# A change to a kernel

A Trainium2 kernel in raw Bass. Each change is traced through the code before it is run; then its result is given, and at the end why.

## The inputs

From the reference program:

~~~python
D_MODEL = 1024
BATCH = 1
SEQ = 128
DEPTH = 1
DEC_BATCH = 1
DEC_SEQ = 512
PAST_LEN = 128
GRID_W = 64
N_HEADS = 8
N_KV_HEADS = 2
GROUP = N_HEADS // N_KV_HEADS
HEAD_DIM = 64
ATTN_WIDTH = N_HEADS * HEAD_DIM
KV_WIDTH = N_KV_HEADS * HEAD_DIM
WINDOW = 128
BLOCK = 128
ROPE_THETA = 10000.0
AXIS_DIM = HEAD_DIM // 2
AXIS_FREQS = AXIS_DIM // 2
CONV_CH = D_MODEL - ATTN_WIDTH
CONV_K = 31
CONV_PAD = CONV_K // 2
IN_WIDTH = ATTN_WIDTH + 2 * KV_WIDTH + 2 * CONV_CH
MIX_WIDTH = ATTN_WIDTH + CONV_CH
N_KEYS = 128
N_EXPERTS = N_KEYS * N_KEYS
PEER_HEADS = 8
PEER_QDIM = 256
PEER_HALF = PEER_QDIM // 2
PEER_TOPK = 16
PEER_TOKEN_BLOCK = 128
EPS = 1e-6
kernel_name = "hybrid_dit_swa_conformer_peer_step"
_drawn_inputs = setup_inputs
def setup_inputs(seed: int = 0) -> dict:
    key = jax.random.key(seed)
    ks = jax.random.split(key, 24)
    f = jnp.float32
    n = lambda k, shape, s: jax.random.normal(k, shape, f) * s
    return {
        "x_prompt": n(ks[0], (BATCH, SEQ, D_MODEL), 1.0),
        "x_sample": n(ks[1], (DEC_BATCH, DEC_SEQ, D_MODEL), 1.0),
        "cache_k": n(ks[2], (DEC_BATCH, DEPTH, PAST_LEN, N_KV_HEADS, HEAD_DIM), 1.0),
        "cache_v": n(ks[3], (DEC_BATCH, DEPTH, PAST_LEN, N_KV_HEADS, HEAD_DIM), 1.0),
        "c": n(ks[4], (DEC_BATCH, D_MODEL), 1.0),
        "c_ctx": n(ks[5], (D_MODEL,), 1.0),
        "norm1": 1.0 + n(ks[6], (DEPTH, D_MODEL), 0.01),
        "norm2": 1.0 + n(ks[7], (DEPTH, D_MODEL), 0.01),
        "w_ada": n(ks[8], (DEPTH, D_MODEL, 6 * D_MODEL), 0.5 * D_MODEL ** -0.5),
        "b_ada": n(ks[9], (DEPTH, 6 * D_MODEL), 0.02),
        "w_in": n(ks[10], (DEPTH, D_MODEL, IN_WIDTH), D_MODEL ** -0.5),
        "w_out": n(ks[11], (DEPTH, MIX_WIDTH, D_MODEL), MIX_WIDTH ** -0.5),
        "q_norm": 1.0 + n(ks[12], (DEPTH, HEAD_DIM), 0.01),
        "k_norm": 1.0 + n(ks[13], (DEPTH, HEAD_DIM), 0.01),
        "attn_sink": n(ks[14], (DEPTH, N_HEADS), 0.5),
        "conv_dw": n(ks[15], (DEPTH, CONV_K, CONV_CH), CONV_K ** -0.5),
        "conv_dw_b": n(ks[16], (DEPTH, CONV_CH), 0.02),
        "conv_ln_g": 1.0 + n(ks[17], (DEPTH, CONV_CH), 0.01),
        "conv_ln_b": n(ks[18], (DEPTH, CONV_CH), 0.02),
        "conv_pw": n(ks[19], (DEPTH, CONV_CH, CONV_CH), CONV_CH ** -0.5),
        "peer_wq": n(ks[20], (DEPTH, D_MODEL, PEER_HEADS * PEER_QDIM), D_MODEL ** -0.5),
        "peer_keys": n(ks[21], (DEPTH, PEER_HEADS, 2, N_KEYS, PEER_HALF), PEER_HALF ** -0.5),
        "peer_u": n(ks[22], (DEPTH, N_EXPERTS, D_MODEL), D_MODEL ** -0.5),
        "peer_v": n(ks[23], (DEPTH, N_EXPERTS, D_MODEL), 1.0),
    }
def setup_inputs(seed=0):
    import zlib
    import numpy as np
    out = dict(_drawn_inputs(seed))
    spreads = {}
    factors = {'cache_k': 3.197,
     'cache_v': 11.356,
     'norm1': 5.718,
     'norm2': 11.131,
     'q_norm': 8.0,
     'k_norm': 5.518,
     'attn_sink': 8.0,
     'conv_dw_b': 4.348,
     'conv_ln_g': 36.58,
     'conv_ln_b': 17.754}
    for name, (base, spread) in spreads.items():
        noise = np.random.default_rng([zlib.crc32(name.encode()), seed]).standard_normal(out[name].shape)
        drawn = base * np.exp(spread * noise) if base else spread * noise
        out[name] = __import__('jax').numpy.asarray(drawn.astype(out[name].dtype))
    for name, factor in factors.items():
        out[name] = (out[name] * factor).astype(out[name].dtype)
    return out
~~~

## The kernel

This version passes the check below. Parts that the changes do not touch are left out, as marked.

~~~python
from contextlib import ExitStack
import concourse.bass as bass
from concourse import mybir
F32 = mybir.dt.float32
F32R = mybir.dt.float32r
BF16 = mybir.dt.bfloat16
U32 = mybir.dt.uint32
ACT = mybir.ActivationFunctionType
ALU = mybir.AluOpType
AX_X = mybir.AxisListType.X
P = 128
D = 1024
# ... lines 13 to 15 left out
TILES = N // P
TP = TILES - 1
ORDER = (4, 3, 2, 1, 0)
N_GATHER = 2
N_DENSE = TILES - N_GATHER
ND = N_DENSE * P
HEADS, KV, HD = 8, 2, 64
# ... lines 23 to 28 left out
PH = 8
SB = 2 * PH
TOP = 16
SLOTS = PH * TOP
KEYS = 128
# ... lines 34 to 81 left out
COLS = 32
M_SH1, M_SC1, M_G1, M_SH2, M_SC2, M_G2 = (8 * i for i in range(6))
GSTEPS = SLOTS // 16
NUMBER_STEPS = 2 + len(ID_RUNS)
HEAD_STEPS = 2 * 5 * TILES + len(RUNS) + 5 * TILES + 2
TOP_STEPS = 2 * 5 * TILES + len(RUNS) + 4 * TILES
N_SUMMED = TILES - N_GATHER
GR = 4
GB = 16
JB = 8
STEPS = KEYS // JB
# ... lines 93 to 98 stand in the diff
        if t == TP:
            spans, m0 = [(0, True, TP, 1)], 2
        elif t == 0:
            spans, m0 = [(0, True, 0, 2), (2, False, 0, 1)], 2
        elif t == T_L // P - 1:
            spans, m0 = [(0, False, 0, 1), (1, True, t - 1, 2)], 0
        else:
            spans, m0 = [(0, True, t - 1, 3), (3, False, 0, 1)], 1
        units.append((t, pair, spans, m0, sum(s[3] for s in spans)))
    return units
UNITS = attention_units()
# ... lines 110 to 112 left out
def build(nc, x_in, wblk, vecs, consts, kctx, vctx, keys, table, ublk, vtab, y_out, o_k, o_v):
    ctx = ExitStack()
    with ctx:
        def sb(name, shape, dt=F32):
            return ctx.enter_context(nc.sbuf_tensor(name, shape, dt))
        def sem(name):
            return ctx.enter_context(nc.semaphore(name))
# ... lines 120 to 128 left out
        gw = sb("gw", [P, TILES, SLOTS])
# ... lines 130 to 140 left out
        eT = sb("eT", [P, ND], U32)
        e1T, e2T, gT = (sb(n, [P, ND]) for n in ("e1T", "e2T", "gT"))
        slab = sb("slab", [P, 38400])
        def view(c0, *shape):
            n = 1
            for k in shape:
                n *= k
            flat = slab[:, c0:c0 + n]
            names = "abcd"[:len(shape)]
            if len(shape) == 1:
                return flat
            return flat.rearrange(f"p ({' '.join(names)}) -> p {' '.join(names)}", **dict(zip(names, shape)))
# ... lines 153 to 177 left out
        best, besti = view(21504, TILES, 2, TOP), view(21664, TILES, 2, TOP).bitcast(U32)
        scr = view(25344, 2, TILES, P)
        best_less = view(19776, TILES)
        hit_early, hit_late = view(13824, TILES, N_EARLY, EARLY), view(14624, TILES, CAND, EARLY)
        place_early, place_late = (view(c0, TILES * EARLY * n // 2).bitcast(BF16).rearrange("p (t n k) -> p t n k", t=TILES, n=n)
                                   for c0, n in ((22784, N_EARLY), (23184, CAND)))
        half_early, half_late = view(22784, TILES, EARLY, N_EARLY // 2), view(23184, TILES, EARLY, CAND // 2)
        cand, cand2, eid = view(17824, TILES, CAND), view(18080, TILES, CAND), view(35456, TILES, CAND)
        last_early, last_late = view(35712, N_GATHER, N_EARLY, EARLY), view(36032, N_GATHER, CAND, EARLY)
        half_last_early, half_last_late = view(37312, N_GATHER, EARLY, N_EARLY // 2), view(37472, N_GATHER, EARLY, CAND // 2)
# ... lines 188 to 195 stand in the diff
        rows = view(11264, GR, 2 * D)
        gin = view(33792, 2, NG, QUAD * TG)
        wgt = view(36864, 4, ND)
        slab_at = nc.lookup_mloc(slab).addr
        def split(name, c0, shape):
            return nc.alloc_sbuf_tensor_at(name, shape, F32R, offset=slab_at + 4 * c0)
        whi, uhi, vhi = split("whi", 0, [P, 2, ND]), split("uhi", 768, [P, 2, DC, P]), split("vhi", 3072, [P, 2, D])
# ... lines 203 to 208 stand in the diff
        def bank(b, n=1):
            return psum[:, b:b + n, :].rearrange("p a n -> p (a n)")
        ld_vec = sem("ld_vec"); ld_x = sem("ld_x"); ld_con = sem("ld_con"); ld_sel = sem("ld_sel"); ld_key = sem("ld_key"); cond_zero = sem("cond_zero"); ones_set = sem("ones_set"); cond_set = sem("cond_set")
        mod_set = sem("mod_set"); row_copied = sem("row_copied"); ada_tp = sem("ada_tp"); blk_done = sem("blk_done")
        squares = sem("squares"); sums = sem("sums"); sums_read = sem("sums_read"); inverse = sem("inverse"); root = sem("root"); piled = sem("piled"); x_squared = sem("x_squared")
        scaled = sem("scaled"); h_ready = sem("h_ready"); lin_act = sem("lin_act"); lin_dve = sem("lin_dve"); spread = sem("spread")
        znorm = sem("znorm"); rd_set = sem("rd_set"); root_summed = sem("root_summed"); root_inverse = sem("root_inverse"); rooted = sem("rooted"); rot_done = sem("rot_done"); rot_read = sem("rot_read"); qk_ready = sem("qk_ready"); sc_done = sem("sc_done")
        sc_read = sem("sc_read"); mx_ready = sem("mx_ready"); ex_done = sem("ex_done"); p_ready = sem("p_ready"); tp_done = sem("tp_done")
        tp_read = sem("tp_read"); pv_done = sem("pv_done"); attn_ready = sem("attn_ready"); conv_step = sem("conv_step")
        centred = sem("centred"); yscaled = sem("yscaled"); y_ready = sem("y_ready"); sk_done = sem("sk_done"); sk_read = sem("sk_read")
        slot_summed = sem("slot_summed"); less_set = sem("less_set"); exped = sem("exped"); picked = sem("picked"); found = sem("found"); looked = sem("looked")
        ranked = sem("ranked"); folded = sem("folded"); number_step = sem("number_step"); valued = sem("valued"); valued_early = sem("valued_early"); folded_early = sem("folded_early"); h2_tp = sem("h2_tp"); xg_ready = sem("xg_ready"); shift_laid = sem("shift_laid"); q_scaled = sem("q_scaled"); q_shift = sem("q_shift"); mix_hi = sem("mix_hi"); mix_lo = sem("mix_lo"); out_hi = sem("out_hi"); out_lo = sem("out_lo")
# ... lines 221 to 227 stand in the diff
        summed = sem("summed"); evacuated = sem("evacuated"); fin_tp = sem("fin_tp"); fin_read = sem("fin_read"); stored = sem("stored")
        kv_stored = sem("kv_stored")
        lead_in = [sem(f"lead_in{i}") for i in range(N_LEAD)]
        ring_in = [sem(f"ring_in{i}") for i in range(RING)]
        u_in, v_in, g_in, g_out = ([sem(f"{n}{i}") for i in range(2)] for n in ("u_in", "v_in", "g_in", "g_out"))
        row_in = [sem(f"row_in{i}") for i in range(GR)]
        block = ctx.enter_context(nc.Block())
        def V(col, n=1):
            return vec[:, col:col + n]
        ident = con[:, C_ID:C_ID + P]
        lin, stat = (bank(0, 2), bank(2, 2)), bank(4, 2)
        def g_group(b):
            per = P // TG
            return ORDER[N_GATHER + b // per] * per + b % per
        def token_of(b):
            return g_group(b * 4 // TG) * TG + b * 4 % TG
        def hot_a_split(b):
            return 1 if b % 4 == 3 else 2
        def final_src(k):
            return accs[k][:, 0, :] if k < N_GATHER else rows[:, k - N_GATHER, 0:D]
        @block.sync
        def _(sp):
            def load(blk, n):
                def one(j, i=None):
                    at = blk + j
                    src = wblk[at] if i is None else wblk[bass.ds(i * RING + at, 1)].rearrange("a p c n -> (a p) c n")
                    sp.wait_ge(blk_done, at - RING + 1 if i is None else i * RING + (at - RING + 1))
                    sp.dma_start(ring[:, at % RING], src).then_inc(ring_in[at % RING], 16)
                whole = n // RING
                with sp.Fori(0, whole) as i:
# ... lines 258 to 261 left out
            sp.dma_start(vec[:], vecs).then_inc(ld_vec, 16)
            sp.dma_start(lead[0], wblk[0]).then_inc(lead_in[0], 16)
            sp.dma_start(x[:], x_in).then_inc(ld_x, 16)
            sp.dma_start(con[:, 0:C_ROT], consts[:, 0:C_ROT]).then_inc(ld_sel, 16)
            for j in range(1, N_LEAD):
                sp.dma_start(lead[j], wblk[j]).then_inc(lead_in[j], 16)
            sp.wait_ge(blk_done, ADA_G)
            for at in range(N_LEAD, N_LEAD + RING):
                sp.dma_start(ring[:, at % RING], wblk[at]).then_inc(ring_in[at % RING], 16)
            for dst, src in ((con[:, C_ROT:], consts[:, C_ROT:]), (kc, kctx), (vc, vctx)):
                sp.dma_start(dst, src).then_inc(ld_con, 16)
            load(N_LEAD + RING, S_OUT - N_LEAD - RING)
            sp.dma_start(keyT, keys).then_inc(ld_key, 16)
            load(S_OUT, S_END - S_OUT)
            vv = vtab.rearrange("(i j two) n -> j i (two n)", i=KEYS, two=2)
            def u_pair(b, r):
                sp.dma_start(uraw[:, b].rearrange("p two c n -> p (two c n)"), ublk[r].rearrange("a p n -> (a p) n")).then_inc(u_in[b], 16)
            def v_pair(b, r):
                sp.dma_start(vraw[:, b].rearrange("p two n -> p (two n)"), vv[r].rearrange("a i n -> (a i) n")).then_inc(v_in[b], 16)
            def weights_quad(b, r):
                sp.dma_start(gin[:, b].rearrange("p g m -> p (g m)"), g_dram[r].rearrange("a i g m -> (a i) (g m)")).then_inc(g_in[b], 16)
# ... lines 283 to 298 stand in the diff
            def group_out(b, q0, q1, done):
                sp.dma_start(g_dram[q0:q1, :, g_group(b), :].rearrange("q i m -> i q m"),
                             gbuf[:, b % 2].rearrange("p k t -> p (k t)").rearrange("p (q m) -> p q m", m=QUAD * TG)[:, q0:q1, :]).then_inc(done, 16)
            quads = KEYS // QUAD
# ... lines 303 to 321 stand in the diff
                load_quad(2 * i + 1, 1)
                load_quad(2 * i + 2, 0)
            load_quad(quads - 1, 1, True)
            for k in range(TILES):
                t = ORDER[k]
                sp.wait_ge(fin_read, DC * (k + 1))
                sp.dma_start(y_out[:, :, t * P:(t + 1) * P], x[:, :, t * P:(t + 1) * P]).then_inc(stored, 16)
            sp.wait_ge(stored, 16 * TILES)
        @block.tensor
        def _(pe):
# ... lines 332 to 338 left out
            def ada(seq, b, j0=0, j1=ADA_G):
                for j in range(j0, j1):
                    w = weights(seq + j - j0)
                    for c in range(DC):
                        at = COLS * (c % 4)
                        last = pe.matmul(psum[at:at + COLS, b, j * P:(j + 1) * P], scond[:, c, :], w[:, c, :], start=(c < 4), stop=(c >= DC - 4))
# ... lines 345 to 359 left out
            def linear(dst, w, src, chunks=DC, p0=T_L, fresh=None):
                for c in range(chunks):
                    if fresh is not None:
                        pe.wait_ge(h_ready, fresh + c + 1)
# ... lines 364 to 471 left out
            def score(un):
# ... lines 473 to 475 left out
                for cc in range(2):
# ... lines 477 to 479 left out
                    for at, own, t0, m in spans:
                        for g in range(KV):
                            part = slice(HD * g, HD * g + HD)
# ... lines 483 to 591 left out
            def query_blocks(i, first):
                for j in range(2 if first else 0, RING):
                    pe.wait_ge(lin_act, N_IN + N_PW + j - 1 if first else i * RING + (N_IN + N_PW + j - 1))
# ... lines 595 to 615 left out
            pe.wait_ge(h2_tok, 2 * N_GATHER)
            for k in range(N_DENSE):
                pe.wait_ge(picked, 1)
                pe.wait_ge(dense_looked, 2 * (k + 1))
                pe.wait_ge(slot_summed, 1 + N_SUMMED * (PH - 1))
                pe.transpose(psum[:, k, 0:P], ef[:, N_GATHER + k, :], ident)
                pe.transpose(psum[:, k, P:2 * P], gw[:, N_GATHER + k, :], ident).then_inc(by_slot, 1)
            pe.wait_ge(mod_set, GROUPS1 + 1 + N_MID)
            early = [(n, c, k) for n in range(2) for c in range(DC) for k in range(3)]
            for b in range(ND // 4):
# ... lines 626 to 628 left out
                if b >= 4:
                    pe.wait_ge(g_laid, b - 3)
                for m in range(4):
                    last = pe.matmul(psum[:, 4 + b % 4, m * P:(m + 1) * P], hot_a[:, b % 4, m, :], hot_b[:, b % 4, m, :], start=True, stop=True)
                last.then_inc(g_made, 1)
                if b == ND // 8:
                    pe.wait_ge(slot_set, N_DENSE)
                    pe.wait_ge(hsplit, 2)
                    pe.wait_ge(ulo_set, 2)
                if b >= ND // 8:
                    n, c, k = early[b - ND // 8]
                    w, m = ((uhi[:, n], hhi), (uhi[:, n], hlo), (ulo[:, n], hhi))[k]
                    last = pe.matmul(psum[:, n, 0:ND], w[:, c, :], m[:, c, :], start=(c == 0 and k == 0), stop=(c == DC - 1 and k == 2))
                    if c == DC - 1 and k == 2:
                        last.then_inc(act_done, 1)
            def activations(n, jj):
                b = jj % 2
                pe.wait_ge(uhi_set, n + 1)
                pe.wait_ge(ulo_set, n + 1)
                pe.wait_ge(gel_set, n - 1)
                m_ = 0
                for c in range(DC):
                    for w, m in ((uhi[:, b], hhi), (uhi[:, b], hlo), (ulo[:, jj % 4], hhi)):
                        last = pe.matmul(psum[:, b, 0:ND], w[:, c, :], m[:, c, :], start=(m_ == 0), stop=(m_ == 3 * DC - 1))
                        m_ += 1
                last.then_inc(act_done, 1)
            def outputs(n, jj, start, stop):
                b, r = jj % 2, jj % 4
                for s_ in (whi_set, wlo_set, vhi_set, vlo_set):
                    pe.wait_ge(s_, n + 1)
                for t in range(N_DENSE):
                    part = slice(t * P, (t + 1) * P)
                    for half in range(2):
                        cols = slice(512 * half, 512 * (half + 1))
# ... lines 663 to 674 stand in the diff
                    outputs(i * JB + (jj - 1), jj - 1, False, False)
            outputs(KEYS - 1, JB - 1, False, True)
            for k in range(TILES):
                if k < N_GATHER:
                    pe.wait_ge(summed, k + 1)
                else:
                    pe.wait_ge(evacuated, k - N_GATHER + 1)
                for half in range(2):
                    if k:
                        pe.wait_ge(fin_read, DC * (k - 1) + 4 * half + 4)
                    for c in range(4):
                        last = pe.transpose(psum[:, half, c * P:(c + 1) * P], final_src(k)[:, (4 * half + c) * P:(4 * half + c + 1) * P], ident)
                    last.then_inc(fin_tp, 1)
        @block.scalar
        def _(act):
            def add_shift(half, col, chunks=range(DC)):
                for c in chunks:
                    act.wait_ge(scaled, DC * half + c + 1)
# ... lines 693 to 702 left out
            def copy_rows(done, dst, b):
                act.wait_ge(blk_done, done)
                act.copy(dst, psum[:, b, :]).then_inc(row_copied, 1)
# ... lines 706 to 714 left out
            for b, (kind, c) in enumerate(IN_KINDS):
                act.wait_ge(blk_done, in_done(b))
                src = lin[b % 2][:, 0:N]
                if kind == "v":
                    act.copy(vtok.rearrange("p t n -> p (t n)"), src).then_inc(lin_act, 1)
# ... lines 720 to 804 left out
            def finish_query(j):
                act.wait_ge(blk_done, S_WQ + j + 1)
                act.copy(qshift[:, j, :], lin[j][:, N:N + 2]).then_inc(q_shift, 1)
# ... lines 808 to 816 left out
            act.copy(hhi[:], h[:, :, 0:ND]).then_inc(hsplit, 1)
            def query(b):
# ... lines 819 to 821 left out
                act.copy(q[:, b % RING, :], lin[b % 2][:, 0:N]).then_inc(lin_act, 1)
# ... lines 823 to 849 left out
            for k in range(N_GATHER):
                for half in range(2):
                    act.wait_ge(h2_tp, 2 * k + half + 1)
                    act.copy(h2tok[:, k, 512 * half:512 * (half + 1)], psum[:, 2 * k + half, :]).then_inc(h2_tok, 1)
# ... lines 854 to 857 left out
            weights_of(PH - 1)
            copy_rows(S_ADA3 + 2 * ADA_G, modrow[2][:, 1], 5)
            def u_lead(n, jj, first=False):
                act.wait_ge(u_in[jj // 2 % 2], n * 4 - 4 * (jj % 4) + 16)
                if not (first and jj < 2):
                    act.wait_ge(act_done, n - 1)
                act.copy(uhi[:, jj % 2], uraw[:, jj // 2 % 2, jj % 2]).then_inc(uhi_set, 1)
            act.wait_ge(hsplit, 2)
            for n in range(2):
                u_lead(n, n, True)
            for k in range(N_DENSE):
                t = ORDER[N_GATHER + k]
                act.wait_ge(by_slot, k + 1)
                act.copy(eT[:, t * P:(t + 1) * P], psum[:, k, 0:P]).then_inc(slot_number, 1)
                act.copy(gT[:, t * P:(t + 1) * P], psum[:, k, P:2 * P])
                act.activation(gnT[:, t * P:(t + 1) * P], psum[:, k, P:2 * P], ACT.Copy, scale=-1.0).then_inc(slot_set, 1)
            def distance(b):
                if b % (P // 4) == 0:
                    act.wait_ge(halves_set, b * 4 // P + 1)
                col = token_of(b) + 3
                act.activation(away[:, b % 4, :], con[:, C_IOTA:C_IOTA + KEYS], ACT.Abs, bias=e2T[:, col:col + 1], scale=-1.0).then_inc(away_set, 1)
            def hot_row(b):
                col = token_of(b) + 3
                act.wait_ge(away_set, b + 1)
                if b >= 4:
# ... lines 883 to 888 stand in the diff
            for b in range(2):
                hot_row(b)
            for b in range(ND // 4):
                if b + 3 < ND // 4:
                    distance(b + 3)
                if b + 2 < ND // 4:
                    hot_row(b + 2)
                group, m = divmod(b, TG // 4)
# ... lines 897 to 913 stand in the diff
            def coefficients(n, jj, static=False):
                for e in range(2):
                    at = 2 * (jj % JB) + e
                    act.wait_ge(dots, 2 * n + (e + 1))
                    act.activation(ge[:, at:at + 1], av[:, at:at + 1], ACT.Gelu).then_inc(gelued, 1)
# ... lines 919 to 930 stand in the diff
                coefficients(jj, jj, True)
            with act.Fori(1, STEPS - 1) as i:
                for jj in range(JB):
                    v_lead(i * JB + jj, jj)
                    u_lead(i * JB + (jj + 1), jj + 1)
                    gelu(i * JB + jj, jj)
                    w_lead(i * JB + jj, jj)
                    coefficients(i * JB + jj, jj)
            for jj in range(JB):
                n = KEYS - JB + jj
                v_lead(n, jj)
                if jj + 1 < JB:
                    u_lead(n + 1, jj + 1)
                gelu(n, jj)
                w_lead(n, jj)
                coefficients(n, jj, True)
            for t in range(N_DENSE):
                k = N_GATHER + t
                act.wait_ge(out_done, KEYS)
                act.wait_ge(summed, N_GATHER)
                act.copy(final_src(k), bank(2 + 2 * ORDER[k], 2)).then_inc(evacuated, 1)
        @block.vector
        def _(v):
            steps = [0]
            def step(ins):
                steps[0] += 1
                return ins.then_inc(dve_step, 1)
            def settle():
                v.wait_ge(dve_step, steps[0])
            def read_mod(k, b, n, col):
                v.wait_ge(ada_tp, GROUPS1 - 1 + k)
                bias = V(V_BADA + col, n).unsqueeze(2).broadcast_to([P, n, 2])
                v.tensor_tensor(mod[:, col:col + n, :], psum[:, b, 0:2 * n].rearrange("p (c k) -> p c k", k=2), bias, ALU.add).then_inc(mod_set, 1)
# ... lines 964 to 969 left out
            def inverse_mean(k, r, src, width):
                v.wait_ge(sums, k)
                v.tensor_scalar(r, src, 1.0 / width, EPS, ALU.mult, ALU.add).then_inc(sums_read, 1)
                v.wait_ge(sums_read, k)
                v.reciprocal(r, r).then_inc(inverse, 1)
            def read_pair(g):
# ... lines 976 to 978 left out
                v.tensor_tensor(mod[:, 0:2 * DC, :].rearrange("p (s c) k -> p s c k", s=2)[:, :, pair, :],
                                psum[:, TURN_BANK[g], 2 * ADA_G * g:2 * ADA_G * (g + 1)].rearrange("p (s c k) -> p s c k", s=2, c=2), bias, ALU.add).then_inc(mod_set, 1)
# ... lines 981 to 984 left out
            def rms_scale(half, root_k, chunks=range(DC)):
                v.wait_ge(root, root_k)
                for c in chunks:
                    v.scalar_tensor_tensor(out=h[:, c, 0:T_L], in0=x[:, c, 0:T_L], scalar=gain[:, half, 0, c:c + 1], in1=rb[:, 0:T_L],
                                           op0=ALU.mult, op1=ALU.mult)
                    v.scalar_tensor_tensor(out=h[:, c, T_L:N], in0=x[:, c, T_L:N], scalar=gain[:, half, 1, c:c + 1], in1=rb[:, T_L:N],
                                           op0=ALU.mult, op1=ALU.mult).then_inc(scaled, 1)
            def taps(c, k0, k1):
                for k in range(k0, k1):
# ... lines 994 to 1000 left out
                    else:
                        v.wait_ge(conv_step, TAP_OPS * c + k - 1)
                        ins = v.scalar_tensor_tensor(out=dst, in0=src, scalar=w, in1=dst, op0=ALU.mult, op1=ALU.add)
# ... lines 1004 to 1255 left out
            def tried_numbers(k):
                t = N_GATHER + k
                for hit, place, n in ((hit_early, place_early, N_EARLY), (hit_late, place_late, CAND)):
                    v.tensor_tensor(hit[:, t], place[:, t], eid[:, t, 0:n].unsqueeze(2).broadcast_to([P, n, EARLY]), ALU.mult).then_inc(tried, 1)
            def dense_numbers(k):
                t = N_GATHER + k
                for part, hit in enumerate((hit_early, hit_late)):
                    at = (PH - 1) * TOP + EARLY * part
                    v.wait_ge(tried, 2 * k + part + 1)
                    v.tensor_reduce(ef[:, t, at:at + EARLY], hit[:, t].rearrange("p n k -> p k n"), AX_X, ALU.add).then_inc(dense_looked, 1)
            def u_rest(n, jj):
                v.wait_ge(uhi_set, n + 1)
                v.tensor_tensor(ulo[:, jj % 4], uraw[:, jj // 2 % 2, jj % 2], uhi[:, jj % 2].bitcast(F32), ALU.subtract).then_inc(ulo_set, 1)
            exh = ex.rearrange("p t h k -> p (t h) k")
            v.wait_ge(found, 2 * PH)
            v.wait_ge(number_step, PH * NUMBER_STEPS)
            v.wait_ge(looked, 2 * (PH - 1))
            v.wait_ge(slot_summed, 1 + N_SUMMED * (PH - 1))
            tried_numbers(0)
            v.wait_ge(exped, PH)
            step(v.reciprocal(den[:], den[:]))
            dense_numbers(0)
            tried_numbers(1)
            settle()
            v.tensor_tensor(gw[:].rearrange("p t (h k) -> p (t h) k", h=PH), exh, den[:].unsqueeze(2).broadcast_to([P, TILES * PH, TOP]), ALU.mult)\
                .then_inc(picked, 1)
            dense_numbers(1)
            tried_numbers(2)
            read_mod(2 + N_MID, 6, N_ADA3, M_G2)
            dense_numbers(2)
            for k in range(N_DENSE):
# ... lines 1287 to 1297 stand in the diff
                for b in range(k * P // 4, (k + 1) * P // 4):
                    if b >= 4:
                        v.wait_ge(g_made, b - 3)
                    for m in range(3):
                        col = token_of(b) + m
                        v.tensor_scalar(hot_b[:, b % 4, m, :], con[:, C_IOTA:C_IOTA + KEYS], e2T[:, col:col + 1], gT[:, col:col + 1],
                                        ALU.is_equal, ALU.mult)
                    m0 = hot_a_split(b)
                    col, wide = token_of(b) + m0, [P, 4 - m0, KEYS]
                    v.tensor_tensor(hot_a[:, b % 4, m0:4, :], con[:, C_IOTA:C_IOTA + KEYS].unsqueeze(1).broadcast_to(wide),
                                    e1T[:, col:col + 4 - m0].unsqueeze(2).broadcast_to(wide), ALU.is_equal).then_inc(hot_b_set, 1)
                if k == 0:
                    v.wait_ge(folded_early, PH)
                    v.wait_ge(folded, N_GATHER * PH)
                    for part, half in enumerate((half_last_early, half_last_late)):
                        at = (PH - 1) * TOP + EARLY * part
                        v.tensor_reduce(ef[:, 0:N_GATHER, at:at + EARLY], half, AX_X, ALU.add).then_inc(looked, 1)
                    v.wait_ge(looked, 2 * PH)
                    step(v.tensor_copy(idxu[:, 0:N_GATHER], ef[:, 0:N_GATHER]))
# ... lines 1317 to 1319 left out
            v.wait_ge(h2_tok, 2 * N_GATHER)
            def w_rest(n, jj):
                v.wait_ge(whi_set, n + 1)
                v.wait_ge(w_set, n + 1)
                v.tensor_tensor(wlo[:, jj % 4, :], wgt[:, jj % 4, :], whi[:, jj % 2, :].bitcast(F32), ALU.subtract).then_inc(wlo_set, 1)
            def v_rest(n, jj):
                v.wait_ge(vhi_set, n + 1)
                v.tensor_tensor(vlo[:, jj % 4, :], vraw[:, jj // 2 % 2, jj % 2, :], vhi[:, jj % 2, :].bitcast(F32), ALU.subtract).then_inc(vlo_set, 1)
            def weigh(n, jj):
                v.wait_ge(gel_set, n + 1)
                v.wait_ge(g_in[jj // QUAD], 2 * n - 2 * jj + 16)
                m = jj % QUAD
                wb = wgt[:, jj % 4, :].rearrange("p (g t) -> p g t", t=TG)
                v.tensor_tensor(wb, wb, gin[:, jj // QUAD, :, m * TG:(m + 1) * TG], ALU.mult).then_inc(w_set, 1)
            def dot(n, jj, k, e):
                sl = 2 * jj + e
# ... lines 1336 to 1365 stand in the diff
                    expert_step(GSTEPS, 1, fresh=True)
                with v.Fori(k * GSTEPS + 1, (k + 1) * GSTEPS - k) as i:
                    expert_step(i, k)
            expert_step(STEPS - 1, N_GATHER - 1, False, True)
            v.wait_ge(row_used, N_GATHER * SLOTS)
            for k in range(N_GATHER):
                v.tensor_tensor(accs[k][:, 0, :], accs[k][:, 0, :], accs[k][:, 1, :], ALU.add).then_inc(summed, 1)
            for k in range(TILES):
                t = ORDER[k]
                for c in range(DC):
# ... lines 1376 to 1378 left out
                    v.scalar_tensor_tensor(out=xc, in0=psum[:, c // 4, (c % 4) * P:(c % 4 + 1) * P], scalar=mod[:, M_G2 + c, int(t == TP):int(t == TP) + 1],
                                           in1=xc, op0=ALU.mult, op1=ALU.add).then_inc(fin_read, 1)
        @block.gpsimd
        def _(pool):
            pool.memset(scond[:], 0.0).then_inc(cond_zero, 1)
            pool.memset(ones[:], 1.0).then_inc(ones_set, 1)
            def look_up(i, order, hit_early, hit_late, half_early, half_late):
# ... lines 1386 to 1390 left out
                pool.tensor_scalar(bestf[:, :, 0, :], bestf[:, :, 0, :], float(KEYS), None, ALU.mult).then_inc(number_step, 1)
# ... lines 1392 to 1404 left out
                part = slice(0, len(order))
                each = [P, len(order), N_EARLY, EARLY]
                pool.tensor_tensor(hit_early[:, part], place_early[:, part], eid[:, part, 0:N_EARLY].unsqueeze(3).broadcast_to(each), ALU.mult).then_inc(valued_early, 1)
                for k, t in enumerate(order):
                    pool.tensor_tensor(hit_late[:, t], place_late[:, t], eid[:, t, :].unsqueeze(2).broadcast_to([P, CAND, EARLY]), ALU.mult).then_inc(valued, 1)
                    if t < N_GATHER:
                        pool.wait_ge(valued, i * TILES + (k + 1))
                        pool.tensor_tensor(half_late[:, t].rearrange("p k n -> p n k"), hit_late[:, t, 0:CAND // 2], hit_late[:, t, CAND // 2:CAND], ALU.add).then_inc(folded, 1)
                pool.wait_ge(valued_early, i + 1)
                pool.tensor_tensor(half_early[:, 0:N_GATHER].rearrange("p t k n -> p t n k"), hit_early[:, 0:N_GATHER, 0:N_EARLY // 2],
                                   hit_early[:, 0:N_GATHER, N_EARLY // 2:], ALU.add).then_inc(folded_early, 1)
            pool.wait_ge(hsplit, 1)
            pool.tensor_tensor(hlo[:], h[:, :, 0:ND], hhi[:].bitcast(F32), ALU.subtract).then_inc(hsplit, 1)
# ... lines 1418 to 1421 left out
            def fetch_pair(n, jj, copies, static=False, wait=True):
                q_ = jj % JB
                half = q_ // 4
                if q_ % 4 == 0:
                    pool.tensor_copy(ixr[:, half, :], idxf[:, 2 * n:2 * n + 8] if static else idxf[:, bass.ds(2 * n, 8)]).then_inc(ix_copied, 1)
                    pool.wait_ge(ix_copied, copies)
                for e in range(2):
                    sl = 2 * q_ + e
                    if wait:
                        pool.wait_ge(row_used, 2 * n + (e + 1 - GR))
                    pool.sem_inc(paced_pool, 1)
                    pool.indirect_dma_start(out=rows[:, sl % GR, :], out_offset=None, in_=table,
                                            in_offset=bass.IndirectOffsetOnAxis(ap=ixr[:, half, sl % 8:sl % 8 + 1], axis=0)).then_inc(row_in[sl % GR], 16)
            pool.wait_ge(row_copied, (N_ADA1 + N_ADA2 + N_ADA3) // ADA_G)
            pool.wait_ge(ada_tp, GROUPS1 + 1 + N_MID)
            pool.wait_ge(hsplit, 2)
            pool.wait_ge(h2_tok, 2 * N_GATHER)
# ... lines 1439 to 1557 left out
~~~

## The check

Each version is built for the chip and then run in the instruction-level simulator with its race detector on. The run must end, and the outputs must be finite and agree with the reference within bounds. A version can fail by a data race, a semaphore race, a deadlock, NaN or inf, wrong values, a read of memory that it has not written, or a refusal by the build. The simulator fills memory that was never written with NaN and refuses most reads of bytes that still belong to an earlier tile. The race detector takes semaphore waits and drains, with what follows from them, as order. Queue order serves between TensorE's matmuls and transposes, except in the row-tile case below; on another engine it does not order a compute instruction's write after an earlier compute instruction's read, whatever the distance. It also counts as data races, when nothing orders them, two engines on one PSUM bank and 32-partition quadrant, reads included; two matmuls from different row tiles of one tiling mode into one bank and quadrant; and two Pool instructions in which different Q7 cores both read or both write the same 16 partitions, the cores being counted from each operand's start partition. A wait on an engine's compute instruction covers its earlier compute instructions. Most reads of SBUF or PSUM bytes last written under another tensor's name are refused, padding included.

## Change 1, to the kernel above

~~~diff
--- before.py
+++ after.py
@@ -93,6 +93,7 @@
 TG = 32
 NG = ND // TG
 QUAD = 4
+GELU_AT = 84
 def attention_units():
     units = []
     for t, pair in ((TP, 0), (0, 0), (TP, 1), (0, 1), *((t, pair) for t in range(1, T_L // P) for pair in range(QC // 2))):
@@ -188,8 +189,9 @@
         ex = view(18608, TILES, PH, TOP)
         count = view(19248, CAND * EARLY // 2).bitcast(BF16).rearrange("p (n k) -> p n k", n=CAND)
         accs = (view(9216, 2, D), view(23552, 2, D))
-        e1u, e2u = (view(33792 + n, ND).bitcast(U32) for n in (0, ND))
-        gnT, away = view(34560, ND), view(34944, 4, KEYS)
+        e1u, e2u = (view(n, P).bitcast(U32) for n in (0, P))
+        gnT, away = view(38016, ND), view(256, 4, KEYS)
+        v_raw0 = view(35584, D)
         hot_a, hot_b = view(9216, 4, 4, P), view(3072, 4, 4, P)
         gbuf = view(19456, 2, KEYS, TG)
         uraw, vraw = view(5120, 2, 2, DC, P), view(19456, 2, 2, D)
@@ -203,6 +205,7 @@
         ulo, vlo, wlo = split("ulo", 5120, [P, 4, DC, P]), split("vlo", 19456, [P, 4, D]), split("wlo", 36864, [P, 4, ND])
         mhi, mlo = split("mhi", 19824, [P, DC, N]), split("mlo", 11904, [P, DC, N])
         ohi, olo = split("ohi", 24944, [P, 2, DC, P]), split("olo", 36352, [P, 2, DC, P])
+        vlo0 = split("vlo0", 35584, [P, D])
         hhi, hlo = split("hhi", 27648, [P, DC, ND]), split("hlo", 30720, [P, DC, ND])
         g_dram = nc.dram_tensor("g_dram", [KEYS // QUAD, P, NG, QUAD * TG], F32).ap()
         psum = ctx.enter_context(nc.psum_tensor("psum", [P, 8, 512], F32))
@@ -221,7 +224,7 @@
         h2_tok = sem("h2_tok"); dve_step = sem("dve_step"); topk_step = sem("topk_step"); paced = sem("paced")
         paced_pool = sem("paced_pool"); by_slot = sem("by_slot"); slot_number = sem("slot_number"); slot_set = sem("slot_set"); tried = sem("tried"); dense_looked = sem("dense_looked"); halves_set = sem("halves_set")
         hot_a_set = sem("hot_a_set"); hot_b_set = sem("hot_b_set"); hot_c_set = sem("hot_c_set"); away_set = sem("away_set")
-        g_made = sem("g_made"); g_first = sem("g_first"); g_laid = sem("g_laid"); hsplit = sem("hsplit"); uhi_set = sem("uhi_set"); ulo_set = sem("ulo_set")
+        g_made = sem("g_made"); v_first = sem("v_first"); w_first = sem("w_first"); whi_first = sem("whi_first"); wlo_first = sem("wlo_first"); quad_in = [sem("quad_in0"), sem("quad_in1")]; g_laid = sem("g_laid"); hsplit = sem("hsplit"); uhi_set = sem("uhi_set"); ulo_set = sem("ulo_set")
         vhi_set = sem("vhi_set"); vlo_set = sem("vlo_set"); act_done = sem("act_done"); gel_set = sem("gel_set"); w_set = sem("w_set")
         whi_set = sem("whi_set"); wlo_set = sem("wlo_set"); out_done = sem("out_done"); row_used = sem("row_used")
         ix_copied = sem("ix_copied"); dots = sem("dots"); gelued = sem("gelued"); coef = sem("coef");
@@ -283,16 +286,15 @@
             def block(r):
                 return slice(r, r + 1) if isinstance(r, int) else bass.ds(r, 1)
             def load_quad(q_, odd, last=False, first=False):
-                sp.wait_ge(act_done, 4 * q_ - 2)
-                u_pair(0, block(2 * q_))
+                if not first:
+                    sp.wait_ge(act_done, 4 * q_ - 2)
+                    u_pair(0, block(2 * q_))
                 sp.wait_ge(out_done, 4 * q_ - 2)
                 v_pair(0, block(2 * q_))
                 sp.wait_ge(act_done, 4 * q_)
                 u_pair(1, block(2 * q_ + 1))
                 if not last:
                     sp.wait_ge(w_set, 4 * q_)
-                    if first:
-                        sp.wait_ge(g_out[1], 16 * (NG // 2))
                     weights_quad(1 - odd, block(q_ + 1))
                 sp.wait_ge(out_done, 4 * q_)
                 v_pair(1, block(2 * q_ + 1))
@@ -303,19 +305,25 @@
             sp.wait_ge(blk_done, S_END)
             for b in range(2):
                 u_pair(b, slice(b, b + 1))
+            sp.wait_ge(folded_early, PH)
+            sp.wait_ge(folded, N_GATHER * PH)
+            sp.wait_ge(dense_looked, 2 * N_DENSE)
+            sp.dma_start(v_raw0, vv[0:1].rearrange("a i n -> (a i) n")[:, 0:D]).then_inc(v_first, 16)
             for b in range(NG - 1):
                 sp.wait_ge(g_laid, 8 * (b + 1))
                 group_out(b, 0, quads, g_out[b % 2])
+                sp.dma_start(gin[:, 0, g_group(b), :], gbuf[:, b % 2, 0:QUAD, :].rearrange("p k t -> p (k t)")).then_inc(quad_in[b % 2], 16)
+            sp.wait_ge(g_out[0], 16 * (NG // 2))
+            sp.wait_ge(quad_in[0], 16 * (NG // 2))
+            sp.dma_start(vraw[:, 0, 1, :], vv[0:1].rearrange("a i n -> (a i) n")[:, D:2 * D]).then_inc(v_in[0], 16)
             sp.wait_ge(g_laid, ND // 4)
-            group_out(NG - 1, 0, 2, g_first)
-            sp.wait_ge(g_out[0], 16 * (NG // 2))
-            v_pair(0, slice(0, 1))
-            sp.wait_ge(g_out[1], 16 * (NG // 2 - 1))
-            sp.wait_ge(g_first, 16)
-            weights_quad(0, slice(0, 1))
+            group_out(NG - 1, 0, quads, g_out[1])
             v_pair(1, slice(1, 2))
+            sp.wait_ge(act_done, 2)
+            u_pair(0, slice(2, 3))
+            sp.wait_ge(out_done, 1)
+            sp.wait_ge(g_out[1], 16 * (NG // 2))
             weights_quad(1, slice(1, 2))
-            group_out(NG - 1, 2, quads, g_out[1])
             load_quad(1, 1, first=True)
             load_quad(2, 0)
             with sp.Fori(1, (quads - 2) // 2) as i:
@@ -663,12 +671,29 @@
                         for k, (w, m) in enumerate(((whi[:, b], vhi[:, b]), (whi[:, b], vlo[:, r]), (wlo[:, r], vhi[:, b]))):
                             last = pe.matmul(psum[:, 2 + 2 * t + half, :], w[:, part], m[:, cols], start=start and k == 0, stop=stop and k == 2)
                 last.then_inc(out_done, 1)
+            def first_outputs(t):
+                part = slice(t * P, (t + 1) * P)
+                for half in range(2):
+                    cols = slice(512 * half, 512 * (half + 1))
+                    for k, (w, m) in enumerate(((whi[:, 0], vhi[:, 0]), (whi[:, 0], vlo0), (wlo[:, 0], vhi[:, 0]))):
+                        last = pe.matmul(psum[:, 2 + 2 * t + half, :], w[:, part], m[:, cols], start=k == 0, stop=False)
+                return last
+            pe.wait_ge(vhi_set, 1)
+            pe.wait_ge(vlo_set, 1)
+            pe.wait_ge(whi_first, 1)
+            pe.wait_ge(wlo_first, 1)
+            pe.wait_ge(g_laid, ND // 4 - 2)
+            first_outputs(1)
             pe.wait_ge(g_laid, ND // 4)
+            first_outputs(2)
+            pe.wait_ge(whi_set, 1)
+            pe.wait_ge(wlo_set, 1)
+            first_outputs(0).then_inc(out_done, 1)
             for jj in range(JB):
                 if jj >= 2:
                     activations(jj, jj)
-                if jj:
-                    outputs(jj - 1, jj - 1, jj == 1, False)
+                if jj >= 2:
+                    outputs(jj - 1, jj - 1, False, False)
             with pe.Fori(1, STEPS) as i:
                 for jj in range(JB):
                     activations(i * JB + jj, jj)
@@ -883,6 +908,15 @@
                     act.wait_ge(g_made, b - 3)
                 act.activation(hot_b[:, b % 4, 3, :], away[:, b % 4, :], ACT.Relu, bias=gT[:, col:col + 1], scale=gnT[:, col:col + 1])\
                     .then_inc(hot_c_set, 1)
+            gwf = gw[:].rearrange("p t s -> p (t s)")
+            def v_lead(n, jj, first=False):
+                act.wait_ge(v_in[jj // 2 % 2], n * 4 - 4 * (jj % 4) + 16)
+                if not (first and jj < 2):
+                    act.wait_ge(out_done, n - 1)
+                act.copy(vhi[:, jj % 2, :], vraw[:, jj // 2 % 2, jj % 2, :]).then_inc(vhi_set, 1)
+            def gelu(n, jj):
+                act.wait_ge(act_done, n + 1)
+                act.activation(wgt[:, jj % 4, :], psum[:, jj % 2, 0:ND], ACT.Gelu).then_inc(gel_set, 1)
             act.wait_ge(slot_set, N_DENSE)
             for b in range(3):
                 distance(b)
@@ -897,17 +931,22 @@
                 act.wait_ge(g_made, b + 1)
                 if m == 0 and group >= 2:
                     act.wait_ge(g_out[group % 2], 16 * (group // 2))
+                    act.wait_ge(quad_in[group % 2], 16 * (group // 2))
                 act.copy(gbuf[:, group % 2, :, 4 * m:4 * m + 4],
                          psum[:, 4 + b % 4, :].rearrange("p (t k) -> p k t", t=4)).then_inc(g_laid, 1)
-            gwf = gw[:].rearrange("p t s -> p (t s)")
-            def v_lead(n, jj, first=False):
-                act.wait_ge(v_in[jj // 2 % 2], n * 4 - 4 * (jj % 4) + 16)
-                if not (first and jj < 2):
-                    act.wait_ge(out_done, n - 1)
-                act.copy(vhi[:, jj % 2, :], vraw[:, jj // 2 % 2, jj % 2, :]).then_inc(vhi_set, 1)
-            def gelu(n, jj):
-                act.wait_ge(act_done, n + 1)
-                act.activation(wgt[:, jj % 4, :], psum[:, jj % 2, 0:ND], ACT.Gelu).then_inc(gel_set, 1)
+                if b == GELU_AT:
+                    gelu(0, 0)
+                elif b == ND // 4 - 3:
+                    act.wait_ge(v_first, 16)
+                    act.copy(vhi[:, 0, :], v_raw0).then_inc(vhi_set, 1)
+                elif b == ND // 4 - 2:
+                    act.wait_ge(w_first, 1)
+                    act.copy(whi[:, 0, P:ND], wgt[:, 0, P:ND]).then_inc(whi_first, 1)
+            act.wait_ge(g_laid, ND // 4)
+            act.copy(gin[:, 0, g_group(NG - 1), :].rearrange("p (k t) -> p k t", t=TG), gbuf[:, (NG - 1) % 2, 0:QUAD, :]).then_inc(g_in[0], 16)
+            gelu(1, 1)
+            act.wait_ge(w_set, 1)
+            act.copy(whi[:, 0, 0:P], wgt[:, 0, 0:P]).then_inc(whi_set, 1)
             def w_lead(n, jj):
                 act.wait_ge(w_set, n + 1)
                 act.copy(whi[:, jj % 2, :], wgt[:, jj % 4, :]).then_inc(whi_set, 1)
@@ -919,12 +958,10 @@
                     act.wait_ge(gelued, 2 * n + (e + 1))
                     g_col = slice(2 * n + e, 2 * n + e + 1) if static else bass.ds(2 * n + e, 1)
                     act.activation(cf[:, at:at + 1], gwf[:, g_col], ACT.Copy, scale=ge[:, at:at + 1]).then_inc(coef, 1)
-            for jj in range(JB):
-                if jj < 2:
-                    gelu(jj, jj)
+            coefficients(0, 0, True)
+            for jj in range(1, JB):
                 v_lead(jj, jj, True)
-                if jj:
-                    u_lead(jj + 1, jj + 1)
+                u_lead(jj + 1, jj + 1)
                 if jj >= 2:
                     gelu(jj, jj)
                 w_lead(jj, jj)
@@ -1287,11 +1324,11 @@
                 t = ORDER[N_GATHER + k]
                 part = slice(t * P, (t + 1) * P)
                 v.wait_ge(slot_number, k + 1)
-                step(v.tensor_scalar(e1u[:, part], eT[:, part], 7, None, ALU.logical_shift_right))
-                step(v.tensor_scalar(e2u[:, part], eT[:, part], KEYS - 1, None, ALU.bitwise_and))
+                step(v.tensor_scalar(e1u[:], eT[:, part], 7, None, ALU.logical_shift_right))
+                step(v.tensor_scalar(e2u[:], eT[:, part], KEYS - 1, None, ALU.bitwise_and))
                 settle()
-                step(v.tensor_copy(e1T[:, part], e1u[:, part]))
-                step(v.tensor_copy(e2T[:, part], e2u[:, part]))
+                step(v.tensor_copy(e1T[:, part], e1u[:]))
+                step(v.tensor_copy(e2T[:, part], e2u[:]))
                 settle()
                 v.sem_inc(halves_set, 1)
                 v.wait_ge(slot_set, k + 1)
@@ -1336,30 +1373,52 @@
                 v.wait_ge(row_in[sl % GR], 8 * n - 8 * (jj % (GR // 2)) + 16)
                 v.scalar_tensor_tensor(out=rows[:, sl % GR, 0:D], in0=rows[:, sl % GR, 0:D], scalar=1.0, in1=h2tok[:, k, :],
                                        op0=ALU.mult, op1=ALU.mult, accum_out=av[:, sl:sl + 1]).then_inc(dots, 1)
-            def add_row(n, jj, k, e, first=False, fresh=False):
+            def add_row(n, jj, k, e, fresh=False):
                 sl = 2 * jj + e
                 v.wait_ge(coef, 2 * n + (e + 1))
                 if fresh:
                     v.tensor_scalar(accs[k][:, e, :], rows[:, sl % GR, D:2 * D], cf[:, sl:sl + 1], None, ALU.mult).then_inc(row_used, 1)
                     return
-                if not first:
-                    v.wait_ge(row_used, 2 * n + e)
+                v.wait_ge(row_used, 2 * n + e)
                 v.scalar_tensor_tensor(out=accs[k][:, e, :], in0=rows[:, sl % GR, D:2 * D], scalar=cf[:, sl:sl + 1], in1=accs[k][:, e, :],
                                        op0=ALU.mult, op1=ALU.add).then_inc(row_used, 1)
+            def first_block():
+                wb = wgt[:, 0, :].rearrange("p (g t) -> p g t", t=TG)
+                per = P // TG
+                v.wait_ge(gel_set, 1)
+                v.wait_ge(quad_in[0], 16 * (NG // 2))
+                v.wait_ge(quad_in[1], 16 * (NG // 2 - 1))
+                v.tensor_tensor(wb[:, per:], wb[:, per:], gin[:, 0, per:, 0:TG], ALU.mult).then_inc(w_first, 1)
+                dot(0, 0, 0, 0)
+                v.wait_ge(vhi_set, 1)
+                v.tensor_tensor(vlo0[:], v_raw0, vhi[:, 0, :].bitcast(F32), ALU.subtract).then_inc(vlo_set, 1)
+                v.wait_ge(whi_first, 1)
+                v.wait_ge(w_first, 1)
+                v.tensor_tensor(wlo[:, 0, P:ND], wgt[:, 0, P:ND], whi[:, 0, P:ND].bitcast(F32), ALU.subtract).then_inc(wlo_first, 1)
+                v.wait_ge(g_in[0], 16)
+                v.tensor_tensor(wb[:, 0:per], wb[:, 0:per], gin[:, 0, 0:per, 0:TG], ALU.mult).then_inc(w_set, 1)
+                dot(0, 0, 0, 1)
+                v.wait_ge(whi_set, 1)
+                v.wait_ge(w_set, 1)
+                v.tensor_tensor(wlo[:, 0, 0:P], wgt[:, 0, 0:P], whi[:, 0, 0:P].bitcast(F32), ALU.subtract).then_inc(wlo_set, 1)
+                v.wait_ge(g_made, ND // 4)
+                for e in range(2):
+                    add_row(0, 0, 0, e, fresh=True)
             def expert_step(i, k, first=False, last=False, fresh=False):
-                for jj in range(JB):
+                if first:
+                    first_block()
+                for jj in range(int(first), JB):
                     n = i * JB + jj
                     v_rest(n, jj)
-                    if not (last and jj == JB - 1 or first and jj == 0):
+                    if not (last and jj == JB - 1):
                         u_rest(n + 1, (jj + 1) % JB)
                     weigh(n, jj)
                     dot(n, jj, k, 0)
                     w_rest(n, jj)
                     dot(n, jj, k, 1)
                     for e in range(2):
-                        add_row(n, jj, k, e, first and jj == 0 and e == 0, fresh and jj == 0)
-            v.wait_ge(g_made, ND // 4)
-            expert_step(0, 0, True, fresh=True)
+                        add_row(n, jj, k, e, fresh=fresh and jj == 0)
+            expert_step(0, 0, True)
             for k in range(N_GATHER):
                 if k == 1:
                     v.wait_ge(g_out[1], 16 * (NG // 2))
~~~

### Trace

1. Hunks in order.
 - `GELU_AT = 84` is new.
 - `e1u`/`e2u` shrink to [P,128] at slab 0 and 128. `gnT` moves to 38016..38400, `away` to 256..768, and `v_raw0` is 35584..36608.
 - `vlo0` is an F32R name over `v_raw0`.
 - `g_first` goes. `v_first`, `w_first`, `whi_first`, `wlo_first` and `quad_in[2]` come.
 - SP: `load_quad` with `first` skips its first u load. Quad 0 reaches `gin[:, 0]` by SBUF copies, and the first v block comes in two halves.
 - PE: `first_outputs(t)` on banks 4,5, then 6,7, then 2,3.
 - ACT: `gelu(0,0)`, the `vhi` copy and part of the `whi` copy run inside the g loop, followed by a gin copy with `then_inc(g_in[0], 16)`.
 - DVE: shift scratch is reused per tile, and `first_block` replaces trip jj=0.

2. Constants: TILES 5, N_GATHER 2, ND 384, NG 12, ND//4 = 96. `g_group`: b=0..3 gives groups 8..11, b=4..7 gives 4..7, b=8..11 gives 0..3. The last group (b=11) is group 3.

3. Is the reused `e1u` safe? Each k writes both, `settle()`, copies both, `settle()`. The next k's write therefore follows the completed reads. Cols 0..256 do not meet `away` at 256.

4. What sat in cols 0..768 before? The tenants are declared in lines left out. For `h`, the printed order is enough: ACT waits `h2_tp` to 4 and `hsplit` 2 before any `slot_number`, and DVE waits `slot_number` before writing `e1u`. ACT's `distance` follows the same waits. Pool and PE readers are behind it.

5. `gnT` lies on `wgt[:, 3]`; the half_last views begin at 37312 and 37472. Taking EARLY 8, N_EARLY 20 and CAND 50 from the view spacing, the second ends at 37872, below 38016. `gelu(3)` waits `act_done` 4, issued by PE after g_made 96, which consumed the last ACT rows. The read of `gnT` is complete by then.

6. Does the `v_raw0` DMA race with `eid` (35456..35706), `last_early` or `last_late`? SP waits `folded_early` PH, `folded` 2*PH and `dense_looked` 6. Folding reads both last_* views after `valued` and `valued_early`. DVE reads eid through `tried`, and each `dense_looked` waits its `tried`. All readers are covered.

7. Quad copies: `gbuf[:, b%2, 0:4, :]` flattened is (k t), the same m as group_out's `(q m)` at q=0. Destination is `gin[:, 0, g_group(b), :]`, 128 elements per partition. Copies b=0..10 give quad_in[0] six (96) and quad_in[1] five (80), exactly what DVE waits for. Reuse of gbuf: group 2 waits g_out[0] and quad_in[0] at 16; group 11 waits 80 on both odd ones. No later copy is issued before those waits pass, so shared counts cannot be filled by a neighbour.

8. Group 11: ACT waits g_laid 96, copies gbuf[1] quad 0 into `gin[:, 0, 3, :]` viewed `p k t`, and raises g_in[0] by 16. Is this legal? The Trainium skill's overview page says compute semaphores increment by 1, and the DMA page wants a DMA semaphore dedicated and zero at its first DMA use. Here DMA later uses g_in[0] starting from 16. Arithmetic holds: `weigh` for n=1..3 needs 16, n=8 needs 32, from quad 2's DMA issued after w_set 4. The wait of 16 in `first_block` precedes w_set 4, so only ACT can meet it. Whether the builder refuses the mixed use is not shown; this stays a residual doubt.

9. `gelu(0,0)` at b=84: PE's early list starts at b=48; n=0 ends at b=71 with act_done 1, n=1 at b=95. At b=84 ACT has seen g_made 85, so act_done 1 needs nothing further from ACT. It reads bank 0 while PE writes bank 1 and banks 4..7. It writes 36864..37248, below half_last_early at 37312.

10. `vhi[:, 0]` at b=93 covers 3072..4096, which is hot_b slots 0 and 1, last used by b=92 and 93. ACT has waited g_made 94. Slots 2 and 3 are untouched.

11. `whi[:, 0, P:ND]` at b=94 covers 128..384: e2u and away slot 0. Slot 0 was last read by `hot_row(92)`, whose product PE consumed before g_made 93 (its wait is in the omitted lines 626-628), and ACT holds g_made 95. e2u was read before `halves_set`. Cols 384..768 are written only in `w_lead(1,1)`, after g_made 96.

12. Can the b=94 wait on `w_first` lock? DVE needs gel_set 1 (ACT b=84), quad_in 96/80 (SP after g_laid 88), and the end of its hot loop, needing g_made 92. None needs ACT beyond b=94. hot_row(95) was issued at b=93, so PE can finish b=95 too. DVE's next wait, row_in, depends on Pool, whose loop is left out; ACT by then has w_first. No printed edge closes a cycle.

13. PE banks: g_laid 94 means b=92 (bank 4) and b=93 (bank 5) are evacuated, then `first_outputs(1)` writes 4,5 while ACT may read 7. `first_outputs(2)` waits 96. `first_outputs(0)` uses 2,3, whose bank 2 transpose was read before slot_set 3. Each bank gets start at k==0 and nothing else opens a group there.

14. `first_block` values: `wb[:, 4:]` times gin groups 4..11 is tiles 1 and 2; the rest follows g_in. Each in-place `wlo` part reads wgt bytes still written under slab, and PE reads parts only after wlo_first or wlo_set. vlo0 reads v_raw0 after vhi_set 1, itself behind v_first. w_set, whi_set, wlo_set, vlo_set and out_done each reach 1.

15. Trip jj=1: `v_lead(1,1)` needs v_in[0] = 16, given by the half DMA into `vraw[:, 0, 1]`, which waited g_out[0] and quad_in[0] at 96. `u_rest(2)` resumes. `activations(2)` needs gel_set 1, and `outputs(1)` accumulates with start False. Middle n=4: u_in[0] 32 from `u_pair(0, slice(2,3))`, after act_done 2 freed ulo 0 and 1; v_in[0] 32 after out_done 2. The later trips and the last keep their former formulas.

16. `weights_quad(1, ...)` overwrites v_raw0/vlo0: it waits out_done 1, so PE's reads are over, and both g_out totals are 96 first. accs[0] on hot_a waits g_made 96. accs[1] on gbuf[1] waits g_out[1] 96, and ACT's read of it is behind g_in[0]. `add_row` fresh makes row_used 2, then n=1 waits 2.

17. SP lock: out_done 1 needs v_first, quad copies and group 11, all issued earlier or done by ACT. `first` skips precisely the u load already issued, so counts stay equal.

18. Weighing: no ordering, count or value fault appears. Residual risks are the 16-step increment from ACT on a DMA semaphore and the hidden tenants of cols 0..768. The riskiest new access is the `vhi`/`whi` write into hot_b/away inside the loop, closed by `act.wait_ge(g_made, b + 1)`. The forecast is a pass.

Verdict before the run: it passes the check (chance of passing: 77 in 100).

### Result

The version passed the check.

## Why change 1 passed

A near version failed with a data race:

~~~text
RaceCondition: Single-core race (core 0)
WRITE(slab) without proper synchronization with prior op READ(slab) which is DVE instruction #1115, but this WRITE is only synchronized with DVE instructions through #1113. The current op is SDMA packets on HWDGE queue of SP (qSPDynamicHW) engines 0,1,2,3,4,5,6,7,8,9,10,11,12,13,14,15 (#99 on engine 0).
Prior Instruction I-7243 : DVE TensorTensor out=[dt.float32@slab_set+15424:[[38400, 128], [1, 400]]] in=[dt.bfloat16@slab_set+47168:[[76800, 128], [1, 400]], dt.float32@slab_set+35556:[[38400, 128], [1, 50], [0, 8]]] op=AluOpType.mult  update:S[tried]++1
[cut]
~~~

From that version to this one:

~~~diff
--- before.py
+++ after.py
@@ -308,4 +308,5 @@
             sp.wait_ge(folded_early, PH)
             sp.wait_ge(folded, N_GATHER * PH)
+            sp.wait_ge(dense_looked, 2 * N_DENSE)
             sp.dma_start(v_raw0, vv[0:1].rearrange("a i n -> (a i) n")[:, 0:D]).then_inc(v_first, 16)
             for b in range(NG - 1):
~~~

The easiest break is the early fetch of the first v block. `v_raw0 = view(35584, D)` lies partly on `eid`, at 35456 to 35706. `tried_numbers` has DVE read `eid` for tiles 2, 3 and 4.

After `blk_done`, the near version's SP waited before this load only for `folded_early` and `folded`. Both are raised by Pool, and the message shows that nothing SP had waited for reached those DVE reads. The message names such a read: it starts at 35556 and has 50 columns, which is tile 2 of `eid` (35456 + 100), and it writes 15424, which is tile 2 of `hit_late`. It ends at 35606 and so shares 22 columns with `v_raw0`. The writer is an SP DMA ordered only through #1113, while the read is #1115. The message does not print the DMA's destination; the added line stands just before the `v_raw0` load, so that load is the likely writer.

`sp.wait_ge(dense_looked, 2 * N_DENSE)` supplies the order. Each `dense_looked` follows `v.wait_ge(tried, 2 * k + part + 1)`, so the count 6 implies that all six `tried` products are complete. The check's rule decides the case: waits, with what follows from them, count as order.

The trace in hindsight. The forecast was right. Step 6 decided it: it found the `eid` overlap and closed it through `dense_looked` 6 and `tried`, the very line that the near version lacked. Recounted: 96 and 80 on `quad_in`, `act_done` 1 at b=71, `eid` ending at 35706 and the second half_last view at 37872.

The pass settles for the builder and simulator that ACT may raise `g_in[0]` by 16 (step 8); it settles nothing about the chip. The pass also reports no clash over the hidden tenants of columns 0 to 768 (step 4). Step 4, step 11 (the PE wait in omitted lines), step 12 (Pool's loop) and the folding reads in step 6 rested on lines left out.

To carry over. When a DMA is moved earlier onto bytes shared with older views, list each engine and each DMA that reads or writes those bytes and find a wait that covers each one. A semaphore raised by Pool covers a DVE read only if Pool's waits, with what follows from them, cover that read.
